# A change to a kernel

A Trainium2 kernel in raw Bass. Each change is traced through the code before it is run; then its result is given, and at the end why.

## The inputs

From the reference program:

~~~python
D_MODEL = 1024
BATCH = 1
SEQ = 1024
DEPTH = 1
CHUNK = 64
D_MIX = D_MODEL
D_MLSTM = D_MIX // 2
D_POOL = D_MIX - D_MLSTM
N_MLSTM_HEADS = 4
HEAD_DIM = D_MLSTM // N_MLSTM_HEADS
POOL_WINDOWS = (2, 4, 8, 16)
N_POOL_GROUPS = len(POOL_WINDOWS)
POOL_GROUP_DIM = D_POOL // N_POOL_GROUPS
CONV_WIDTH = 4
D_FF = 4 * D_MODEL
OFF_Q = 0
OFF_K = OFF_Q + D_MLSTM
OFF_V = OFF_K + D_MLSTM
OFF_G = OFF_V + D_MLSTM
OFF_O = OFF_G + 2 * N_MLSTM_HEADS
OFF_P = OFF_O + D_MLSTM
D_IN = OFF_P + D_POOL
ALPHA = (2.0 * DEPTH) ** 0.25
BETA = (8.0 * DEPTH) ** -0.25
LN_EPS = 1e-5
_first_inputs = first_inputs
_narrow_inputs = first_inputs
N_META = 16
Q_BLOCK = 128
D_CONV = 512
CONV_WIDTH_2 = 31
N_HEADS = 8
QK_NOPE = 64
QK_ROPE = 32
V_HEAD = 64
D_ATTN = N_HEADS * V_HEAD
Q_LORA = 384
KV_LORA = 256
ROPE_THETA = 10000.0
D_MIX_2 = D_CONV + D_ATTN
D_IN_2 = 2 * D_CONV + Q_LORA + KV_LORA + QK_ROPE
D_FF_2 = 2816
FFN_CONV_WIDTH = 3
EPS = 1e-6
NEG = -1e30
D_MIX_3 = 2 * D_MODEL
def setup_inputs(seed=0):
    out = dict(first_inputs(seed))
    for name, value in second_inputs(seed + 1).items():
        if name != "x":
            out[name + "_2"] = value
    for name, value in third_inputs(seed + 2).items():
        if name != "x":
            out[name + "_3"] = value
    return out
def setup_inputs(seed=0):
    import zlib
    import numpy as np
    out = dict(_drawn_inputs(seed))
    spreads = {}
    factors = {}
    for name, (base, spread) in spreads.items():
        noise = np.random.default_rng([zlib.crc32(name.encode()), seed]).standard_normal(out[name].shape)
        drawn = base * np.exp(spread * noise) if base else spread * noise
        out[name] = __import__('jax').numpy.asarray(drawn.astype(out[name].dtype))
    for name, factor in factors.items():
        out[name] = (out[name] * factor).astype(out[name].dtype)
    return out
~~~

## The kernel

This version passes the check below. Parts that the changes do not touch are left out, as marked.

~~~python
from contextlib import ExitStack
import numpy as np
import concourse.bass as bass
from concourse import mybir
P = 128
S = 1024
D = 1024
DC = D // P
META = 16
WIDE = 1044
F32, F32R = mybir.dt.float32, mybir.dt.float32r
ACT, ALU, AX = mybir.ActivationFunctionType, mybir.AluOpType, mybir.AxisListType
# ... lines 13 to 21 left out
H2, QK, NOPE, ROPE = 8, 96, 64, 32
# ... lines 23 to 49 left out
class Lane:
    def __init__(self, e, own):
        self.e, self.own, self.tail, self.seen = e, own, None, {}
    def wait_ge(self, stream, value):
        if self.seen.get(stream.name, 0) < value:
            self.seen[stream.name] = value
            self.e.wait_ge(stream.sem, stream.base + value)
    def settle(self):
        if self.tail is not None:
            self.wait_ge(*self.tail)
# ... lines 60 to 68 left out
    def tt(self, out, a, b, op, inc=None):
        self.mark(self.e.tensor_tensor(out, a, b, op), inc)
    def ts(self, out, a, s1, s2, op0, op1, inc=None):
# ... lines 72 to 75 left out
    def stt(self, out, a, s, b, op0, op1, inc=None):
        self.mark(self.e.scalar_tensor_tensor(out, a, s, b, op0, op1), inc)
    def scan(self, out, a, b, first, op0, op1, inc=None):
        self.mark(self.e.tensor_tensor_scan(out, a, b, first, op0, op1), inc)
    def reduce(self, out, a, op, inc=None, negate=False):
        self.mark(self.e.tensor_reduce(out, a, AX.X, op, negate=negate), inc)
    def reciprocal(self, out, a, inc=None):
        self.mark(self.e.reciprocal(out, a), inc)
    def dcopy(self, out, a, inc=None):
        self.mark(self.e.tensor_copy(out, a), inc)
    def memset(self, out, value, inc=None):
        self.mark(self.e.memset(out, value), inc)
    def act(self, out, a, func, bias=0.0, scale=1.0, accum=None, inc=None):
        if accum is None:
            self.mark(self.e.activation(out, a, func, bias=bias, scale=scale), inc)
        else:
            self.mark(self.e.activation(out, a, func, bias=bias, scale=scale, accum_out=accum), inc)
    def copy(self, out, a, inc=None):
        self.mark(self.e.copy(out, a), inc)
    def mm(self, products, inc, transpose=False):
        for out, lhsT, rhs, start, stop in products:
            if transpose:
                ins = self.e.transpose(out, lhsT, rhs)
            else:
                ins = self.e.matmul(out, lhsT, rhs, start=start, stop=stop, skip_group_check=True)
        self.mark(ins, inc)
# ... lines 102 to 117 left out
class Core:
    def __init__(self, nc, ctx, dram):
        self.nc, self.ctx, self.dram, self.streams, self.totals = nc, ctx, dram, {}, {}
# ... lines 121 to 130 left out
        self.products, self.finished, self.at = {}, [], {}
# ... lines 132 to 135 left out
        self.res = sb("res", [P, DC, WIDE])
# ... lines 137 to 142 left out
        self.ps = ctx.enter_context(nc.psum_tensor("psum", [P, 8, 512], F32))
# ... lines 144 to 154 left out
    def sbuf(self, name, shape, dt=F32, ctx=None):
        return (ctx or self.ctx).enter_context(self.nc.sbuf_tensor(name, shape, dt))
# ... lines 157 to 165 left out
        before = []
# ... lines 167 to 175 left out
        self.products[key] = p
        return p, before
    def view(self, p, rows=slice(0, P)):
        return self.ps[rows, p.first:p.first + p.width, 0:p.cols]
    def product(self, t, key, chunks, hi, lo, pieces, ready, parts=1):
        p, before = self.claim(key, len(pieces), pieces[0][1], parts)
# ... lines 182 to 185 left out
        for i, (t0, m) in enumerate(pieces):
            for k in range(len(chunks)):
# ... lines 188 to 198 left out
                last = i == len(pieces) - 1
# ... lines 200 to 211 left out
        before = []
# ... lines 213 to 219 left out
        self.products[key] = p
# ... lines 221 to 305 left out
        a.act(out, out, ACT.Exp, scale=-0.5, inc=inc)
    def root_newton(self, v, out, scratch, sums, n, eps, inc=None, sums_taken=None):
# ... lines 308 to 313 left out
        v.tt(out, out, scratch, ALU.mult, inc=inc)
# ... lines 315 to 342 left out
        v.tt(x, x, mean, ALU.subtract, inc=self.centred)
# ... lines 344 to 350 left out
        v.stt(x, x, self.k.column(gain, k), root, ALU.mult, ALU.mult, inc=self.scaled)
# ... lines 352 to 354 left out
        v.ts(x, x, self.k.column(shift, k), None, ALU.add, None, inc=self.scaled)
class Mixer1:
# ... lines 357 to 377 left out
        self.q_in, self.k_in, self.q_t, self.k_t = T[3], T[4], T[5], T[6]
        self.v_f, self.v_t, self.m_bc, self.floor, self.prob = T[7], T[8], T[9], T[10], T[11]
# ... lines 380 to 382 left out
        self.size_f, self.softplus, self.rows = s("gate_size"), s("gate_softplus"), s("gate_rows")
# ... lines 384 to 387 left out
        self.score, self.shifted, self.exped = s("scores"), s("weights_shifted"), s("weights_exp")
        self.weighted, self.summed = s("scores_weighted"), s("values_summed")
        self.w_total, self.w_summed = s("weights_total"), s("weights_summed")
        self.size_den, self.copied, self.h_half = s("denominator_size"), s("values_copied"), s("h_half")
# ... lines 392 to 411 left out
        k, products = self.k, []
# ... lines 413 to 447 left out
    def pe_attend(self, t, h, fill):
        k, ps = self.k, self.k.ps
# ... lines 450 to 459 left out
        def scores(i):
            half, j, t0, w = self.BLOCKS_OF[i]
            if i < 2:
                t.wait_ge(self.silu, 2 * h + 1)
                t.wait_ge(self.k_ready, h + 1)
                t.wait_ge(self.spread_out, 4 * h + 3 + i)
            else:
                t.wait_ge(self.weighted, 12 * h + i - 1)
            t.mm([(ps[:, 4 + i % 2, 0:w], self.k_t[:, j * P:(j + 1) * P], self.q_t[:, t0:t0 + w], True, True)], self.score)
# ... lines 469 to 475 left out
        for i, (half, j, t0, w) in enumerate(self.BLOCKS_OF):
# ... lines 477 to 480 left out
            first, last = i in (0, 4), i in (3, 11)
# ... lines 482 to 485 left out
            if first:
                t.wait_ge(self.mixed, h)
                t.wait_ge(self.copied, 2 * h + half)
# ... lines 489 to 502 left out
        k, ps = self.k, self.k.ps
# ... lines 504 to 557 left out
    def act_attend(self, a, h):
        k, ps = self.k, self.k.ps
# ... lines 560 to 568 left out
        def exp(i):
            pr = self.prob[:, (i % 2) * 512:(i % 2) * 512 + self.BLOCKS_OF[i][3]]
            a.wait_ge(self.shifted, 12 * h + i + 1)
# ... lines 572 to 593 left out
    def act(self, a):
        k = self.k
        self.act_at = [0]
        k.cast(a, -2)
        for c in range(8):
            a.wait_ge(self.x_landed[c], 16)
            a.copy(k.x_hi[:, c, 0:S], k.res[:, c, 0:S], inc=self.x_rounded)
            if c == 0:
                k.cast(a, -1)
        k.cast(a, 0)
        e_row = self.work[0:4, 1, 0:S]
        self.act_products(a, "gates")
        a.wait_ge(self.size_f, 1)
        a.act(e_row, e_row, ACT.Exp, scale=-1.0)
        a.settle()
        a.wait_ge(k.ones_set, 1)
        a.act(e_row, e_row, ACT.Ln, bias=k.tiny[0:4, 2:3], inc=self.softplus)
        self.act_products(a, ("head", 0))
        self.act_prepare(a, 0)
        for h in range(H1):
            self.act_attend(a, h)
            self.act_products(a, ("head", h + 1))
            if h + 1 < H1:
                self.act_prepare(a, h + 1)
        a.wait_ge(*k.products["pool", 3].done)
        for i, c in enumerate(self.ORDER):
            if c < 4:
                a.wait_ge(self.mixed, c + 1)
                a.copy(k.x_hi[:, c, 0:S], self.mix[:, c, 0:S], inc=self.m_rounded)
            else:
                g = c - 4
                a.wait_ge(self.pool_mm, g + 1)
                a.act(halves_of(k.x_hi[:, c, 0:S]), k.ps[:, 4 + 2 * (g % 2):6 + 2 * (g % 2), :], ACT.Copy,
                      scale=k.column("pool_scale", g), inc=self.m_rounded)
# ... lines 628 to 642 left out
    def dve_pools(self, v, name):
        k = self.k
        for p in k.since(self.dve_at, name):
# ... lines 646 to 651 left out
            for step in range(g + 1):
# ... lines 653 to 656 left out
                src, dst = dst, (self.k_in if dst is self.q_in else self.q_in)
# ... lines 658 to 661 left out
    def dve_quotient(self, v, h, half):
# ... lines 663 to 672 left out
        v.wait_ge(self.copied, 2 * h + half + 1)
        v.tt(self.hbuf[:, sl], self.m_bc[:, sl], self.floor[:, sl], ALU.mult, inc=self.h_half)
        yield True
    def dve_attend(self, v, h):
        k, ps = self.k, self.k.ps
        self.dve_pools(v, ("attend", h))
        def shift(i):
# ... lines 680 to 684 left out
            v.ts(pr, self.m_bc[:, t0:t0 + w], self.b_cols[:, j, h:h + 1], 0.0, ALU.subtract, ALU.max, inc=self.shifted)
# ... lines 686 to 718 left out
    def dve(self, v):
        k, ps, work = self.k, self.k.ps, self.work
# ... lines 721 to 725 left out
        for c in range(8):
            v.wait_ge(self.x_rounded, c + 1)
            v.tt(k.x_lo[:, c, 0:S], k.res[:, c, 0:S], k.x_hi[:, c, 0:S].bitcast(F32), ALU.subtract, inc=self.x_ready)
# ... lines 729 to 749 left out
        v.tt(B, i_row, A, ALU.subtract, inc=self.rows)
        v.settle()
        v.scan(M, one_row, B, 0.0, ALU.mult, ALU.max, inc=self.rows)
        v.settle()
        v.tt(AM, A, M, ALU.add, inc=self.rows)
# ... lines 755 to 771 left out
class Ffn1:
# ... lines 773 to 775 left out
    def __init__(self, core, mixer, norm):
        self.k, self.mixer, self.norm, s = core, mixer, norm, core.s
        self.kept = ExitStack()
        self.total2 = core.sbuf("squares_2", [P, WIDE], ctx=self.kept)
        with ExitStack() as ctx:
            with ExitStack() as inner:
                self.h_hi = core.sbuf("h1_hi", [P, 6, S], F32R, ctx=inner)
                self.h_lo = core.sbuf("h1_lo", [P, 6, S], F32R, ctx=inner)
                self.tmp = core.sbuf("h1_tmp", [P, 2, S], ctx=inner)
                self.total = core.sbuf("total_1", [P, S], ctx=inner)
            plain = core.sbuf("h1_plain", [P, 2, 6, S], ctx=ctx)
# ... lines 787 to 790 left out
        *self.squares2, self.root_tmp2 = [core.x_plain[:, 1, c, META + 512:META + S] for c in range(4)]
# ... lines 792 to 800 left out
        self.x2_squares = [self.part2[0], self.part2[1]] + [self.total2[:, META + 512 * i:META + 512 * i + 512] for i in range(2)]
    def sp(self, d):
# ... lines 803 to 805 left out
        for i in range(4):
            d.dma(k.res[:, 2 * i:2 * i + 2, META:META + S], dram["x"][2 * i:2 * i + 2].rearrange("k p t -> p k t"), self.x_again[i])
        k.load(d, k.at["norm 2"][0])
        d.wait_ge(*k.products["ff1", FF1 - 1, None].done)
        d.dma(k.res[:, :, 0:META], dram["meta"], self.meta)
        for i in range(2):
# ... lines 812 to 814 left out
            c0, c1 = (0, META + 512) if i == 0 else (META + 512, WIDE)
            d.dma(dram["spill_2"][:, :, c0:c1], k.res[:, :, c0:c1], self.h0_spilled)
    def h_done(self, j):
        return self.event[(j, 1) if j < 4 else (j, None)] + 1
    def pe_out_first(self, t):
        k, m_ready, products = self.k, self.mixer.m_ready, []
        for m in range(3):
# ... lines 822 to 827 left out
            products.append((p, tile))
# ... lines 829 to 842 left out
    def pe_hidden(self, t, j, half):
        pieces = TWO if half is None else TWO[half:half + 1]
        yield from self.k.product(t, ("ff1", j, half), [block_of("w_ff1", c, j * P) for c in range(8)], self.k.hi, self.k.lo, pieces,
                                  lambda c, i: [(self.x1_ready, 8 * (i if half is None else half) + c + 1)])
    def rows_of(self, g):
        return range(4 * g, 4 * g + 4) if g < 6 else range(24, 26) if g == 6 else range(26, 32)
    def pe_project(self, t, g, half=None):
        ks = self.rows_of(g)
        for m in range(8):
            yield from self.k.product(t, ("ff2", g, m, half), [block_of("w_ff2", c, m * P) for c in ks],
                                      lambda c: self.h_hi[:, ks[c] % 6, :], lambda c: self.h_lo[:, ks[c] % 6, :],
                                      TWO if half is None else TWO[half:half + 1], lambda c, i: [(self.h_ready, self.h_done(ks[c]))])
    def pe_norm(self, t, u, squares, fill, n, name):
# ... lines 856 to 858 left out
        self.k.label(("sum " + name, i))
# ... lines 860 to 868 left out
    def pe(self, t):
# ... lines 870 to 899 left out
        t.mm([(k.ps[:, 7, 0:META], k.ones[:, :], self.part2[0][:, META * c:META * c + META], c == 0, c == 7) for c in range(8)],
# ... lines 901 to 904 left out
        k.label(("sum 2", 0))
# ... lines 906 to 924 left out
    def pe_next_square(self, t, half, c):
        n = 8 * half + c
        t.wait_ge(self.x2_square, n + 1)
        t.mm([(self.k.ps[:, 6 + half, :], self.k.ones[:, :], self.x2_squares[n % 4], c == 0, c == 7)], self.x2_summed)
    def act_products(self, a, name):
        k = self.k
        for p in k.since(self.act_at, name):
# ... lines 932 to 936 left out
            r = self.tmp[:, j % 2, :] if half is None else self.tmp[:, j % 2, 512 * half:512 * half + 512]
            h = self.h_hi[:, j % 6, :] if half is None else self.h_hi[:, j % 6, 512 * half:512 * half + 512]
# ... lines 939 to 941 left out
            a.act(halves_of(r) if half is None else r, k.view(p) if half is None else k.ps[:, p.first, 0:512], ACT.Relu, inc=p)
# ... lines 943 to 948 left out
    def act_norm(self, a, u, squares, mean, root, name, eps, apply):
        i, cols = u % 2, slice(512 * (u % 2), 512 * (u % 2) + 512)
        self.norm.act_mean(a, u, mean)
        self.act_products(a, ("sum " + name, i))
# ... lines 953 to 961 left out
    def act(self, a):
# ... lines 963 to 979 left out
        for c in range(8):
            a.act(k.x_hi[:, c, 0:META], k.res[:, c, 0:META], ACT.Copy, scale=k.column("mix_norm_g_2", c), inc=self.edge_rounded)
        a.act(self.part2[0][:, 0:8 * META].rearrange("p (k t) -> p k t", k=8), k.res[:, :, 0:META], ACT.Square, inc=self.edge_square)
        self.act_products(a, "project 7")
        a.wait_ge(self.edge_summed, 1)
        a.copy(self.total2[:, 0:META], k.ps[:, 7, 0:META])
        def apply_2(half, c):
# ... lines 987 to 992 left out
            a.act(k.x_hi[:, c, META + cols.start:META + cols.stop], x, ACT.Copy, scale=k.column("mix_norm_g_2", c), inc=self.x2_rounded)
# ... lines 994 to 996 left out
        self.act_products(a, ("sum 2", 0))
# ... lines 998 to 1015 left out
    def dve_products(self, v, name):
        k = self.k
        for p in k.since(self.dve_at, name):
# ... lines 1019 to 1026 left out
            elif p.key[0] == "ff1":
                _, j, half = p.key
                e = self.event[j, half]
                cols = slice(0, S) if half is None else slice(512 * half, 512 * half + 512)
# ... lines 1031 to 1035 left out
            else:
# ... lines 1037 to 1039 left out
                if half is None:
# ... lines 1041 to 1052 left out
    def dve_norm(self, v, u, mean, root, tmp, name, gain, eps, split):
# ... lines 1054 to 1056 left out
        self.dve_products(v, ("sum " + name, i))
# ... lines 1058 to 1069 left out
    def dve(self, v):
# ... lines 1071 to 1084 left out
        v.memset(k.res[:, :, META + S:WIDE], 0.0)
        for x in (k.x_hi, k.x_lo):
            v.memset(x[:, :, META + S:WIDE].bitcast(F32), 0.0)
        for c in range(8):
            v.wait_ge(self.edge_rounded, c + 1)
            v.stt(k.x_lo[:, c, 0:META], k.res[:, c, 0:META], k.column("mix_norm_g_2", c), k.x_hi[:, c, 0:META].bitcast(F32),
# ... lines 1091 to 1098 left out
        def split_2(half, c):
            real = slice(META + 512 * half, META + 512 * half + 512)
# ... lines 1101 to 1104 left out
        self.dve_products(v, ("sum 2", 0))
# ... lines 1106 to 1131 left out
PIECES2 = [(0, 400, (0, 1, 2, 3)), (400, 384, (4, 5, 6)), (784, 256, (7, 8))]
CHUNKS2 = [(h, p, b) for h in range(H2) for p, (_, _, tiles) in enumerate(PIECES2) for b in range(tiles[-1] + 1)]
A_HEAD = len(CHUNKS2) // H2
class Mixer2:
    TAPS = dict(gate=[(0, 0), (1, 5), (1, 5), (1, 5)], a=(5, 5, 5, 0), row=(4, 5, 4, 5, 5), rot=2, kv=1, q=2)
    ROUND_AT = 8
    SCORE_AT = {10: 3, 11: 8, 12: 2, 13: 7, 14: 1, 15: 6, 16: 4, 17: 5}
    ROW_AT = {17: (0,), 19: (1, 2)}
    SMALL = (0, 4, 8)
    STEPS, LAST_STEP = 91, 140
    def __init__(self, core, ffn):
        self.k, self.ffn, s = core, ffn, core.s
        self.total = ffn.total2
        with ffn.kept, ExitStack() as ctx:
            self.mix = core.sbuf("mix_2", [P, 8, WIDE], ctx=ctx)
            self.u_pad = core.sbuf("u_padded", [P, 4, CONV2 - 1 + WIDE], ctx=ctx)
            work = core.sbuf("work_2", [P, 3, WIDE], ctx=ctx)
# ... lines 1149 to 1161 stand in the diff
        plain = core.x_plain
        self.keys = [plain[:, 1, 5, :], plain[:, 1, 6, :], plain[:, 1, 7, :]]
        self.q_t = [work[:, WIDE * i:WIDE * i + WIDE] for i in range(2)]
        self.keys_r, self.q_r = [core.x_hi[:, 5 + i, :] for i in range(2)], core.x_hi[:, 7, :]
        self.A = [self.u_pad[:, c, 0:WIDE] for c in range(4)]
        self.rope_landed, self.rms_sum, self.rms_guess = s("rope_landed"), s("rms_sum"), s("rms_guess")
        self.gate_sig, self.gate_scaled = s("gate_sigmoid"), s("gate_scaled")
        self.row_square, self.row_total = s("latent_square"), s("latent_total")
        self.part, self.p_rounded, self.p_ready = s("latent_normed"), s("latent_rounded"), s("latent_ready")
        self.heads_set = s("heads_buffers_set")
        self.q_rounded = s("queries_rounded")
        self.scored, self.shifted, self.inverted = s("scores_2"), s("softmax_shift"), s("softmax_inverse")
        self.filled, self.copied = s("ring_bank_filled"), s("ring_bank_copied")
        self.weighed, self.o_copied, self.o_out = s("values_weighed"), s("head_copied"), s("head_out")
# ... lines 1176 to 1180 left out
    def sp(self, d):
# ... lines 1182 to 1186 left out
        d.wait_ge(self.weighed, len(CHUNKS2))
        d.wait_ge(self.o_out, 3 * H2)
        for i in range(4):
            d.dma(k.res[:, 2 * i:2 * i + 2, :], dram["spill_2"][:, 2 * i:2 * i + 2, :], self.h0_back[i])
    def early_taps(self):
        return sum(sum(x) if isinstance(x, tuple) else x for x in (*self.TAPS["gate"], self.TAPS["a"], self.TAPS["row"], self.TAPS["rot"],
# ... lines 1193 to 1196 left out
    def pe_branch(self, t):
# ... lines 1198 to 1200 left out
        for n, summed in enumerate((1, 8, 13)):
            t.wait_ge(self.u_step_v, summed)
            self.u_ring.append([])
            for t0, m in THREE:
                r, bank = self.pe_ring(t)
                t.mm([(k.ps[:, bank, 0:m], k.ones[:, :], self.A[0][:, t0:t0 + m], True, True)], self.filled)
                self.u_ring[n].append(r)
# ... lines 1208 to 1210 left out
    def act_sums(self, a, n, out, scale):
        for r, (t0, m) in zip(self.u_ring[n], THREE):
            a.wait_ge(self.filled, r + 1)
            a.act(out[:, t0:t0 + m], self.k.ps[:, 3 + r % 3, 0:m], ACT.Copy, scale=scale, inc=self.copied)
# ... lines 1215 to 1292 left out
    def act_u_row(self, a, c):
        a.wait_ge(*self.k.products["q2", 7, 2].done)
        a.wait_ge(*self.k.products["keys", 3, 2].done)
# ... lines 1296 to 1300 left out
    def pe_ones(self, t, key, total, stream, value, inc):
        k = self.k
        p, before = k.claim(key, 3, 348)
# ... lines 1304 to 1306 left out
        t.mm(k.ones_of(total, THREE, range(p.first, p.first + 3)), inc)
# ... lines 1308 to 1314 left out
    def pe_first(self, t):
        k, x2_ready, products = self.k, self.ffn.x2_ready, []
        for name, col in (("gate", 512), ("a", 0)):
# ... lines 1318 to 1323 left out
            products.append((p, tile))
# ... lines 1325 to 1343 left out
    def pe_ring(self, t, freed=None):
# ... lines 1345 to 1347 left out
        if freed is None:
            self.copies += 1
            freed = (self.copied, self.copies)
        self.ring_freed.append(freed)
        return r, 3 + r % 3
    def pe_values(self, t):
        k = self.k
        yield from k.moving_product(t, "v2", [("w_ukv_2", c * P, P, [(0, 2 * j * P + 64, 64), (64, (2 * j + 1) * P + 64, 64)])
                                              for c in range(2) for j in range(4)],
                                    [k.x_hi[:, 3 + c, :] for c in range(2)], [k.x_lo[:, 3 + c, :] for c in range(2)],
                                    [0] + [META + n * P for n in range(8)], lambda c: (self.p_ready, c + 1))
    def pe_keys(self, t, j, bank=None):
        k = self.k
        yield from k.product_by_piece(t, ("keys", j), [("w_ukv_2", c * P, P, [(0, 2 * j * P, 64), (64, (2 * j + 1) * P, 64)]) for c in range(2)],
                                      lambda c: k.x_hi[:, 3 + c, :], lambda c: k.x_lo[:, 3 + c, :], THREE, lambda c: [(self.p_ready, c + 1)],
                                      1, bank)
    def pe_queries(self, t, h, bank=None):
        k, c = self.k, h * QK
# ... lines 1366 to 1372 left out
    def first_key(self, i):
        return META + (i - 1) * P if i else 0
    def first_col(self, i):
        return META if i in (4, 8) else 0
    def scores(self, i):
        b, nk = (0 if i > 4 else 2), META + i * P - self.first_col(i)
        return self.k.ps[:, b:b + -(-nk // 512), :].rearrange("p a b -> p (a b)")[:, 0:nk]
    def small_scores(self):
        return self.k.ps[:, 2, 144:144 + 16 * len(self.SMALL)]
    def pe_score(self, t, h, i):
        n, q0 = self.items, self.first_key(i)
        self.items += 1
# ... lines 1385 to 1391 stand in the diff
        if n >= 2:
            t.wait_ge(self.shifted, n - 1)
# ... lines 1394 to 1401 stand in the diff
                         for x, j in enumerate(self.SMALL)]
        t.mm(products, self.scored)
    def pe_row(self, t, h, p):
        r, bank = self.pe_ring(t)
        self.rows[h, p] = r
        t.wait_ge(self.shifted, 8 * h + (8 if p else 5))
        products, c = [], 0
        for i in PIECES2[p][2]:
            w = P if i else META
            column = self.neg_max[:, h % 2, i:i + 1] if i else self.neg_max[:, h % 2, 9:10]
            products.append((self.k.ps[0:1, bank, c:c + w], column, self.ident_r[:, 0:w], True, True))
            c += w
        t.mm(products, self.filled)
    def chunk(self, c):
        h, p, b = CHUNKS2[c]
        t0, m, tiles = PIECES2[p]
        q0 = max(t0, self.first_key(b))
        return slice(0, P if b else META), q0, t0 + m - q0
    def pe_chunk(self, t, c):
        h, p, b = CHUNKS2[c]
        rows, q0, m = self.chunk(c)
        r, bank = self.pe_ring(t)
# ... lines 1424 to 1434 stand in the diff
        c0 = q0 - PIECES2[p][0]
# ... lines 1436 to 1442 stand in the diff
        return 3 * CHUNKS2[c][0] + CHUNKS2[c][1]
    def columns(self, u):
        m = PIECES2[u % 3][1]
        return [(x, min(P, m - x * P)) for x in range(-(-m // P))]
    def pe_column(self, t, u):
        r, bank = self.pe_ring(t, (self.inverted, u + 1))
        self.sums_ring.append(r)
        t.wait_ge(self.o_copied, u + 1)
        raw = self.o_raw[u % 2]
        t.mm([(self.k.ps[0:w, bank, x:x + 1], raw[64:65, x * P:x * P + w], self.k.ident[64:65, 64:65], True, True)
              for x, w in self.columns(u)], self.filled, transpose=True)
    def pe_spread(self, t, u):
        r, bank = self.pe_ring(t, (self.o_out, u + 1))
        self.spread_ring.append(r)
        t.wait_ge(self.inverted, u + 1)
        t.mm([(self.k.ps[0:64, bank, x * P:x * P + w], self.inverse[0:w, u % 2, x:x + 1].broadcast_to([w, 64]), self.k.ident[0:w, 0:w], True, True)
              for x, w in self.columns(u)], self.filled, transpose=True)
    def pe(self, t):
        k = self.k
        self.ring_freed, self.copies, self.items, self.u_ring = [], 0, 0, []
        self.rows, self.chunk_ring, self.sums_ring, self.spread_ring = {}, [], [], []
# ... lines 1464 to 1488 left out
        for c in range(len(CHUNKS2)):
# ... lines 1490 to 1492 left out
            if c + 2 < len(CHUNKS2):
# ... lines 1494 to 1502 left out
            if self.ended(c - 2) is not None:
                self.pe_column(t, self.ended(c - 2))
            if self.ended(c - 4) is not None:
# ... lines 1506 to 1511 left out
        t.wait_ge(self.shifted, 8 * H2)
# ... lines 1513 to 1527 left out
    def rms_parts(self):
        return [(lambda x: halves_of(x[:, META:META + S]), self.k.ps[:, 6:8, :]), (lambda x: x[:, 0:META], self.total[:, 0:META])]
    def act_gate(self, a, c):
        p = self.k.products["gate", c]
        self.k.cast(a, p.tiles)
        if c == 0:
# ... lines 1534 to 1541 left out
            a.act(self.rms[:, 0:META + S], self.rms[:, 0:META + S], ACT.Exp, scale=-0.5, inc=self.rms_guess)
# ... lines 1543 to 1545 left out
        a.act(self.sig, self.sig, ACT.Sigmoid, inc=self.gate_sig)
# ... lines 1547 to 1557 left out
    def act_products(self, a, name):
        k = self.k
        for p in k.since(self.act_at, name):
# ... lines 1561 to 1563 left out
            cols = None if i is None else slice(THREE[i][0], THREE[i][0] + THREE[i][1])
            bank = k.ps[:, p.first, :]
            if kind == "v2":
                rows = slice(0, P if n else META)
                a.wait_ge(self.p_ready, 2)
                a.copy(self.v_t[rows, n, :, 0:64], bank[rows, :].rearrange("p (h c) -> p h c", h=H2), inc=p)
            elif kind == "keys":
                if n:
                    a.wait_ge(self.filled, self.last_chunk(2 * n - 2))
                    a.wait_ge(self.scored, 16 * n)
                for x in range(2):
                    rows = bank[64 * x:64 * x + 64, 0:p.cols]
                    a.act(self.keys[(2 * n + x) % 3][0:64, cols], rows, ACT.Copy, scale=QK ** -0.5)
                    a.act(self.keys_r[x][0:64, cols], rows, ACT.Copy, scale=QK ** -0.5, inc=p if x else None)
            else:
                if n >= 2:
                    a.wait_ge(self.filled, self.last_chunk(n - 2))
                a.copy(self.q_t[n % 2][0:64, cols], bank[0:64, 0:p.cols], inc=p)
        k.cast(a, k.at[name][0])
    def last_chunk(self, h):
        return self.chunk_ring[A_HEAD * h + A_HEAD - 1] + 1
    def act_round(self, a, h):
        for m in range(3):
            a.wait_ge(*self.k.products["q2", h, m].freed)
        a.wait_ge(self.scored, 8 * h)
        a.copy(self.q_r[0:QK, 0:META + S], self.q_t[h % 2][0:QK, 0:META + S], inc=self.q_rounded)
    def act_row(self, a, h, p):
        r, (t0, m, _) = self.rows[h, p], PIECES2[p]
        a.wait_ge(self.filled, r + 1)
        a.copy(self.q_t[h % 2][QK:QK + 1, t0:t0 + m], self.k.ps[0:1, 3 + r % 3, 0:m], inc=self.copied)
    def act_exp(self, a, c):
# ... lines 1595 to 1601 stand in the diff
        a.wait_ge(self.weighed, c + 1)
        a.wait_ge(self.o_out, u - 1)
        a.copy(self.o_raw[u % 2][0:65, 0:m], self.k.ps[0:65, 6, 0:m], inc=self.o_copied)
    def act_o_row(self, a, c):
        k, A = self.k, self.A
        a.wait_ge(self.o_out, 6 * (c + 1))
        a.wait_ge(self.u_step_v, 14)
        a.wait_ge(self.o_total, c - 1)
        a.act(A[2] if c else A[3], self.M[4 + c], ACT.Square, inc=self.o_square)
        a.wait_ge(self.filled, self.last_chunk(H2 - 1))
        a.wait_ge(*k.products["keys", 3, 2].done)
        a.act(k.x_hi[:, 4 + c, :], self.M[4 + c], ACT.Copy, scale=k.column("attn_out_g_2", c), inc=self.m_rounded)
    def act(self, a):
# ... lines 1615 to 1638 left out
        for c in range(len(CHUNKS2)):
            h, s = divmod(c, A_HEAD)
            if c + 2 < len(CHUNKS2):
# ... lines 1642 to 1649 left out
            if self.ended(c) is not None:
# ... lines 1651 to 1661 left out
        for m in range(8):
# ... lines 1663 to 1665 left out
            a.act(self.T[9] if m else self.T[8], k.res[:, m, :], ACT.Square, inc=self.h_square)
# ... lines 1667 to 1670 left out
    def act_out_row(self, a, m):
        k = self.k
        a.wait_ge(*k.products["uo" if m < 4 else "oo", 7].done)
        a.act(k.x_hi[:, m, :], k.res[:, m, :], ACT.Copy, scale=k.column("ffn_norm_g_2", m), inc=self.n_rounded)
# ... lines 1675 to 1679 left out
    def dve_gate(self, v, c, branch):
        k = self.k
        p = k.products["gate", c]
        if c == 0:
            all_of = slice(0, META + S)
            root, scratch = self.rms[:, all_of], self.M[2][:, all_of]
            v.wait_ge(self.rms_guess, 1)
            v.memset(self.rms[:, META + S:WIDE], 1.0)
# ... lines 1688 to 1721 left out
        v.tt(thirds_of(self.T[i]), k.view(p), thirds_of(self.rms), ALU.mult, inc=p)
# ... lines 1723 to 1730 left out
    def dve_rotate_keys(self, v):
# ... lines 1732 to 1741 left out
        v.stt(out[64:96, :], out[64:96, :], QK ** -0.5, self.rms[64:96, :], ALU.mult, ALU.mult)
    def dve_products(self, v, name):
        k = self.k
        for p in k.since(self.dve_at, name):
            if p.key[0] == "q2":
# ... lines 1747 to 1750 left out
                if h >= 2:
                    v.wait_ge(self.filled, self.last_chunk(h - 2))
                v.settle()
                v.tt(parts[64:128, :], k.ps[64:128, p.first, 0:p.cols], self.rope_t[64:128, cols], ALU.mult)
                v.settle()
                v.tt(self.q_t[h % 2][64:96, cols], parts[64:96, :], parts[96:128, :], ALU.add, inc=p)
    def dve_heads(self, v):
        v.settle()
        for keys in self.keys:
            v.dcopy(keys[64:96, :], self.k_rot[64:96, :], inc=self.heads_set)
            v.memset(keys[96:97, :], 1.0, inc=self.heads_set)
        for keys in self.keys_r:
# ... lines 1763 to 1773 stand in the diff
        to = self.neg_max[:, h % 2, :]
# ... lines 1775 to 1785 stand in the diff
        r = self.sums_ring[u]
        v.wait_ge(self.filled, r + 1)
        if u >= 2:
            v.wait_ge(self.filled, self.spread_ring[u - 2] + 1)
        whole = [x for x, w in self.columns(u) if w == P]
        for x, w in self.columns(u):
            if w < P:
                v.reciprocal(self.inverse[0:w, u % 2, x:x + 1], self.k.ps[0:w, 3 + r % 3, x:x + 1])
        v.reciprocal(self.inverse[:, u % 2, 0:len(whole)], self.k.ps[:, 3 + r % 3, 0:len(whole)], inc=self.inverted)
    def dve_head_out(self, v, u):
        r, (t0, m, _), h = self.spread_ring[u], PIECES2[u % 3], u // 3
        rows = slice(64 * (h % 2), 64 * (h % 2) + 64)
        v.wait_ge(self.filled, r + 1)
# ... lines 1799 to 1808 left out
    def dve_out_row(self, v, m):
        k = self.k
        v.wait_ge(self.n_rounded, m + 1)
        v.stt(k.x_lo[:, m, :], k.res[:, m, :], k.column("ffn_norm_g_2", m), k.x_hi[:, m, :].bitcast(F32), ALU.mult, ALU.subtract,
              inc=self.n_ready)
    def dve(self, v):
# ... lines 1815 to 1844 left out
        for c in range(len(CHUNKS2)):
# ... lines 1846 to 1851 left out
            if self.ended(c - 2) is not None:
                self.dve_inverse(v, self.ended(c - 2))
            if self.ended(c - 4) is not None:
# ... lines 1855 to 1862 left out
        for m in range(8):
            p, x = k.products["uo", m], k.res[:, m, :]
# ... lines 1865 to 1868 left out
        for m in range(8):
            p, x = k.products["oo", m], k.res[:, m, :]
# ... lines 1871 to 1883 left out
class Ffn2:
    RING = 5
    def __init__(self, core, mixer):
        self.k, self.mixer, s = core, mixer, core.s
        with ExitStack() as ctx:
            self.h_hi = core.sbuf("h2_hi", [P, self.RING, S], F32R, ctx=ctx)
            self.h_lo = core.sbuf("h2_lo", [P, self.RING, S], F32R, ctx=ctx)
            self.up = core.sbuf("up_2", [P, 2, S + 2], ctx=ctx)
            self.conv = core.sbuf("up_conv_2", [P, 2, S], ctx=ctx)
            self.rms = core.sbuf("ffn_rms", [P, WIDE], ctx=ctx)
            self.gains = core.sbuf("gains_3", [P, 8], ctx=ctx)
# ... lines 1895 to 1899 left out
        for ks in [list(range(0, 2))] + [list(range(g, g + 4)) for g in range(2, FF2, 4)]:
            ahead = min(ks[-1] + 2, FF2)
            self.groups.append((list(range(done, ahead)), ks))
# ... lines 1903 to 1906 left out
    def pe(self, t):
        k = self.k
        for g, (js, ks) in enumerate(self.groups):
# ... lines 1910 to 1913 left out
            last = g == len(self.groups) - 1
            if last:
                self.pe_first_two(t, g, ks)
            for m in range(2 if last else 0, 8):
# ... lines 1918 to 1922 left out
        t.mm(k.ones_of(self.conv[:, 0, :], TWO, (4, 5)), self.moments)
        t.mm(k.ones_of(self.conv[:, 1, :], TWO, (6, 7)), self.moments)
    def pe_first_two(self, t, g, ks):
        k, products = self.k, []
# ... lines 1927 to 1930 left out
        for m in range(2):
# ... lines 1932 to 1934 left out
            products.append(p)
# ... lines 1936 to 1943 left out
    def act(self, a):
        k = self.k
        a.wait_ge(self.mixer.n_ready, 8)
        a.wait_ge(self.mixer.rms_sum, 4)
        k.root_guess(a, thirds_of(self.rms[:, :]), k.view(k.products["h rms",]), D, EPS, self.guess)
        for g, (js, ks) in enumerate(self.groups):
            last = g == len(self.groups) - 1
            for j in js:
                for i in range(2):
                    k.cast(a, k.products["up", j, i].tiles)
                a.wait_ge(self.convolved, j + 1)
                a.act(self.conv[:, 0, :], self.conv[:, 0, :], ACT.Silu, inc=self.silu)
                a.wait_ge(self.gated, j + 1)
                if j >= self.RING:
                    a.wait_ge(*k.products["down", self.group_of[j - self.RING], 7].done)
                a.copy(self.h_hi[:, j % self.RING, :], self.conv[:, 0, :], inc=self.h_rounded)
            for m in range(8):
                k.cast(a, k.products["down", g, m].tiles)
                if last:
                    x = k.real(m)
                    a.wait_ge(self.h_ready, FF2)
                    a.wait_ge(*k.products["down", g, m].freed)
                    a.wait_ge(self.total, 2 * (m - 1))
                    a.act(self.up[:, 0, 0:S] if m else self.conv[:, 0, :], x, ACT.Square, inc=self.square)
                    a.act(self.up[:, 1, 0:S] if m else self.conv[:, 1, :], x, ACT.Square, scale=k.column("final_norm_g_2", m), inc=self.square)
                    a.wait_ge(*k.products["up", FF2 - 1, 1].done)
                    a.act(k.x_hi[:, m, 0:S], x, ACT.Copy, scale=self.gains[:, m:m + 1], inc=self.x3_rounded)
    def dve(self, v):
# ... lines 1972 to 1978 left out
        for g, (js, ks) in enumerate(self.groups):
            last = g == len(self.groups) - 1
            for j in js:
                for i in range(2):
# ... lines 1983 to 1987 left out
                    v.tt(thirds_of(up), k.view(p), thirds_of(self.rms[:, META - 2:META + S]), ALU.mult, inc=p)
# ... lines 1989 to 2005 left out
            for m in range(8):
                if m < 7:
                    add(m + 1)
                if not last:
# ... lines 2010 to 2018 left out
class Mixer3:
    FILL_V, FILL_NORM, FILL_SGU, FILL_FIRST, FILL_STEP, FILL_ROOT = 4, 2, 4, 3, 2, 10
    SCALE, TAU = P ** -0.5, 1.0 / 16.0
    def __init__(self, core, ffn, norm):
# ... lines 2023 to 2025 left out
        with ExitStack() as ctx:
            self.mix = core.sbuf("mix_3", [P, 8, S], ctx=ctx)
            work = core.sbuf("work_3", [P, 7, S], ctx=ctx)
            self.w_a2 = core.sbuf("w_a2", [16, 4, P], ctx=ctx)
            self.pair = core.sbuf("pair_scores", [P, 2, P], ctx=ctx)
            self.ends = core.sbuf("chunk_decay", [P, 16], ctx=ctx)
            self.states = core.sbuf("states", [P, 4, 256], ctx=ctx)
        self.M = [self.mix[:, i, :] for i in range(8)]
        self.W = W = [work[:, i, :] for i in range(7)]
        self.T = T = [core.res[:, i, 0:S] for i in range(8)]
# ... lines 2036 to 2058 left out
    def sp(self, d):
# ... lines 2060 to 2063 left out
        d.dma(dram["spill_3"][:, :, 0:S], k.res[:, :, META:META + S], self.spilled)
# ... lines 2065 to 2091 left out
    def pe_turn(self, t, src, nth):
        ps = self.k.ps
        for half in range(2):
            t.wait_ge(self.turned_out, 2 * nth + half - 1)
            t.mm([(ps[:, 6 + half, n * P:(n + 1) * P], src[:, (4 * half + n) * P:(4 * half + n + 1) * P], self.k.ident[:, :], True, True)
                  for n in range(4)], self.turned, transpose=True)
    def pe_sgu(self, t):
        k, ps = self.k, self.k.ps
# ... lines 2100 to 2106 left out
        k.label("v3 sum")
# ... lines 2108 to 2117 left out
        for g in range(8):
            vt = self.vt[g % 2]
            for half in range(2):
                t.wait_ge(self.v_normed, 8 * half + g + 1)
                t.wait_ge(self.vt_ready, 2 * g + half - 1)
                t.mm([(ps[:, 6 + half, i * P:(i + 1) * P], self.M[g][:, (4 * half + i) * P:(4 * half + i + 1) * P], k.ident[:, :], True, True)
# ... lines 2124 to 2128 left out
            t.mm([(ps[:, 4 + n // 4, (n % 4) * P:(n % 4 + 1) * P], vt[:, n * P:(n + 1) * P], self.w_s[:, g, :], True, True) for n in range(8)],
# ... lines 2130 to 2133 left out
    def pe_update(self, t, h, c):
        ps, n, rows = self.k.ps, c // 2, slice(64 * (c % 2), 64 * (c % 2) + 64)
# ... lines 2136 to 2139 left out
        t.mm([(ps[:, 7, i * P:(i + 1) * P], self.kd_tok[rows, n * P:(n + 1) * P], v[rows, n * P:(n + 1) * P], True, True)
              for i, v in enumerate(self.v)], self.kv)
    def pe_scores(self, t, h, n):
# ... lines 2143 to 2147 left out
        t.mm([(self.k.ps[:, 4 + n % ahead, 0:P], self.ke[:, cols], self.qe[:, cols], True, True)], self.score)
    def state_of(self, c):
        return self.states[:, c % 4, :]
    def pe_gla(self, t):
        k, ps = self.k, self.k.ps
        drain(self.pe_next_head(t, 0))
        k.label(("next", 0))
        for h in range(H3):
# ... lines 2156 to 2165 left out
            t.mm([(ps[:, 4 + i, :], self.w_a2[:, h, :], self.lr[0:16, i * 512:(i + 1) * 512], True, True) for i in range(2)], self.gate_mm)
# ... lines 2167 to 2176 left out
            k.label(("scores", h))
            for n in range(8):
# ... lines 2179 to 2183 left out
                for i, v in enumerate(self.v):
                    o = i * P
                    products.append((ps[:, 6, o:o + P], v[:, cols], self.pair[:, n % 2, :], True, False))
                    if n:
                        products.append((ps[:, 6, o:o + 64], self.state_of(2 * n)[:, o:o + P], self.qb[:, n * P:n * P + 64], False, False))
                    products.append((ps[:, 6, o + 64:o + P], self.state_of(2 * n + 1)[:, o:o + P], self.qb[:, n * P + 64:(n + 1) * P], False, True))
# ... lines 2190 to 2194 left out
                t.mm(products, self.o_mm)
# ... lines 2196 to 2204 left out
            if h == 3:
                advance(fill, 8)
                self.pe_half_sum(t, 1)
                k.label("last sum")
# ... lines 2209 to 2212 left out
            t.mm(k.ones_of(self.ke, TWO, (4, 5)), self.o_sum)
# ... lines 2214 to 2217 left out
    def pe_half_sum(self, t, i):
        t.wait_ge(self.o_total, 4 + i)
        t.wait_ge(self.b_out, 8 * i)
        t.mm([(self.k.ps[:, 5, :], self.k.ones[:, :], self.lr[:, 0:512], True, True)], self.o_sum)
# ... lines 2222 to 2240 left out
    def act_sgu(self, a):
        k, ps = self.k, self.k.ps
        self.act_products(a, "v3")
        for u in (4, 5):
            self.norm.act_mean(a, u, self.mean[:, 512 * (u - 4):512 * (u - 3)])
            if u == 4:
                self.act_products(a, "v3 sum")
# ... lines 2248 to 2265 left out
    def act_gla(self, a):
        k, ps = self.k, self.k.ps
        self.act_products(a, ("next", 0))
        for h in range(H3):
# ... lines 2270 to 2272 left out
            a.act(self.e_t, self.e_t, ACT.Exp, scale=-1.0)
# ... lines 2274 to 2276 left out
            a.act(self.ends[:, :], self.chunks(self.b_t)[:, :, CHUNK - 1:CHUNK].rearrange("p c l -> p (c l)"), ACT.Exp, scale=self.TAU)
            a.wait_ge(self.less, h + 1)
            a.act(self.e_t, self.kd, ACT.Exp, scale=self.TAU, inc=self.grown)
            a.act(self.ke, self.kd, ACT.Exp, scale=-self.TAU, inc=self.grown)
            a.act(self.qb, self.b_t, ACT.Exp, scale=self.TAU, inc=self.grown)
# ... lines 2282 to 2339 left out
    def act(self, a):
        k, ps = self.k, self.k.ps
        self.act_at, self.activated = [k.at["ffn 2"][1]], {}
        k.cast(a, k.at["ffn 2"][0])
        a.wait_ge(self.ffn.moments, 2)
        k.root_guess(a, halves_of(self.rms), ps[:, 4:6, :], D, EPS, self.guess)
        a.wait_ge(self.scale_ready, 1)
        k.root_guess(a, self.rms2, self.tmp, D, EPS, self.guess)
        self.act_sgu(a)
        self.act_gla(a)
# ... lines 2350 to 2390 left out
        k, ps = self.k, self.k.ps
# ... lines 2392 to 2426 left out
        ps = self.k.ps
# ... lines 2428 to 2443 left out
        k, ps = self.k, self.k.ps
# ... lines 2445 to 2553 left out
        k, ps = self.k, self.k.ps
# ... lines 2555 to 2569 left out
class Out3:
    A_ROWS = [2, 3, 4, 0, 1, 5, 6, 7]
    ROWS = [0, 1, 2, 3, 4, 5, 10, 11, 6, 7, 12, 8, 9, 13, 14, 15]
    def __init__(self, core, mixer, out):
        self.k, self.mixer, self.out, s = core, mixer, out, core.s
        with ExitStack() as ctx:
# ... lines 2576 to 2579 left out
            last = core.sbuf("last_scratch", [P, 2, 512], ctx=ctx)
# ... lines 2581 to 2585 left out
        self.copied, self.square, self.added, self.summed = s("y_copied"), s("y_square"), s("y_total"), s("y_summed")
# ... lines 2587 to 2636 left out
        k, products = self.k, []
# ... lines 2638 to 2705 left out
    def act(self, a):
        k = self.k
        self.act_at = [k.at["last sum"][1]]
        k.cast(a, k.at["mix 3"][0])
        self.act_products(a, "half 3")
        a.wait_ge(self.summed, 1)
        k.root_guess(a, self.root(0)[0], k.ps[:, 6, :], D, EPS, self.guess)
        self.act_products(a, "rest 3")
        for c in range(8):
            self.act_products(a, ("post", c))
        self.act_products(a, "end")
        a.wait_ge(self.summed, 2)
        k.root_guess(a, self.root(1)[0], k.ps[:, 7, :], D, EPS, self.guess)
# ... lines 2719 to 2749 left out
    ctx = ExitStack()
    with ctx:
        core = Core(nc, ctx, dram)
# ... lines 2753 to 2789 left out
    for i, (name, row, rows, cols) in enumerate(blocks):
        src = inputs[name][0]
        for to, start, n in cols:
# ... lines 2793 to 2837 left out
~~~

## The check

Each version is built for the chip and then run in the instruction-level simulator with its race detector on. The run must end, and the outputs must be finite and agree with the reference within bounds. A version can fail by a data race, a semaphore race, a deadlock, NaN or inf, wrong values, a read of memory that it has not written, or a refusal by the build. The simulator fills memory that was never written with NaN and refuses most reads of bytes that still belong to an earlier tile. The race detector takes semaphore waits and drains, with what follows from them, as order. Queue order serves between TensorE's matmuls and transposes, except in the row-tile case below; on another engine it does not order a compute instruction's write after an earlier compute instruction's read, whatever the distance. It also counts as data races, when nothing orders them, two engines on one PSUM bank and 32-partition quadrant, reads included; two matmuls from different row tiles of one tiling mode into one bank and quadrant; and two Pool instructions in which different Q7 cores both read or both write the same 16 partitions, the cores being counted from each operand's start partition. A wait on an engine's compute instruction covers its earlier compute instructions. Most reads of SBUF or PSUM bytes last written under another tensor's name are refused, padding included.

## Change 1, to the kernel above

~~~diff
--- before.py
+++ after.py
@@ -1149,13 +1149,14 @@
             self.neg_max = core.sbuf("softmax_shift_columns", [P, 2, 12], F32R, ctx=ctx)
             self.ident_r = core.sbuf("identity_rounded", [P, P], F32R, ctx=ctx)
             self.inverse = core.sbuf("softmax_inverse_columns", [P, 2, 4], ctx=ctx)
-            self.mask = core.sbuf("chunk_mask", [1, 2 * P], F32R, ctx=ctx)
+            self.own_max = core.sbuf("own_chunk_shift", [P, 9], ctx=ctx)
         self.M = [self.mix[:, i, :] for i in range(8)]
         self.T = T = [core.res[:, i, :] for i in range(8)] + [work[:, i, :] for i in range(3)] + [self.total[:, :]]
         self.rms, self.comp_total, self.sig = T[8], T[9], T[10]
         self.k_rot, self.rope_t = self.M[6], self.M[7]
         res, work = core.res[:, :, :].rearrange("p a b -> p (a b)"), work[:, :, :].rearrange("p a b -> p (a b)")
         self.probs = [res[:, 400 * i:400 * i + 400] for i in range(4)]
+        self.diagonal_probs = [res[:, 2400 + 400 * i:2800 + 400 * i] for i in range(3)]
         self.o_raw = [res[:, 1600 + 400 * i:2000 + 400 * i] for i in range(2)]
         self.v_t = res[:, 3672:8352].rearrange("p (n h c) -> p n h c", n=9, h=H2)
         self.rot_parts = work[:, 2688:3036]
@@ -1385,7 +1386,7 @@
         if n == 0:
             for m in range(9):
                 t.wait_ge(*self.k.products["v2", m].freed)
-            t.wait_ge(self.heads_set, 12)
+            t.wait_ge(self.heads_set, 13)
         for m in range(3):
             t.wait_ge(*self.k.products["keys", h // 2, m].freed)
         t.wait_ge(self.q_rounded, h + 1)
@@ -1394,8 +1395,7 @@
         out, q, keys, k0 = self.scores(i), self.q_r, self.keys_r[h % 2], self.first_col(i)
         nk = META + i * P - k0
         edges = sorted({0, nk} | {e for e in (512,) if e < nk})
-        products = [(out[:, c:e], q[0:QK, q0:q0 + P], keys[0:QK, k0 + c:k0 + e], True, e < nk) for c, e in zip(edges, edges[1:])]
-        products.append((out[:, nk - 64:nk], self.mask[0:1, 0:P], self.mask[0:1, P + 64:2 * P], False, True))
+        products = [(out[:, c:e], q[0:QK, q0:q0 + P], keys[0:QK, k0 + c:k0 + e], True, True) for c, e in zip(edges, edges[1:])]
         if i == 1:
             small = self.small_scores()
             products += [(small[:, 16 * x:16 * x + 16], q[0:QK, self.first_key(j):self.first_key(j) + P], keys[0:QK, 0:META], True, True)
@@ -1424,11 +1424,13 @@
         self.chunk_ring.append(r)
         t.wait_ge(*self.ring_freed[self.rows[h, p]])
         k0, out = self.first_key(b), self.k.ps[rows, bank, 0:m]
-        diagonal = b > 0 and b in PIECES2[p][2]
-        products = [(out, self.keys[h % 3][0:QK + 1, k0:k0 + rows.stop], self.q_t[h % 2][0:QK + 1, q0:q0 + m], True, not diagonal)]
-        if diagonal:
-            products.append((out[:, 0:P], self.mask[0:1, P:2 * P], self.mask[0:1, 0:P], False, True))
-        t.mm(products, self.filled)
+        t.mm([(out, self.keys[h % 3][0:QK + 1, k0:k0 + rows.stop], self.q_t[h % 2][0:QK + 1, q0:q0 + m], True, True)], self.filled)
+    def diagonal(self, c):
+        b = lambda x: CHUNKS2[x][2] > 0 and CHUNKS2[x][2] in PIECES2[CHUNKS2[x][1]][2]
+        return sum(b(x) for x in range(c)) if b(c) else None
+    def probs_of(self, c):
+        n = self.diagonal(c)
+        return self.probs[c % 4] if n is None else self.diagonal_probs[n % 3]
     def pe_weigh(self, t, c):
         h, p, b = CHUNKS2[c]
         rows, q0, m = self.chunk(c)
@@ -1436,7 +1438,7 @@
         t.wait_ge(*self.ring_freed[self.chunk_ring[c]])
         if b == 0:
             t.wait_ge(self.o_copied, 3 * h + p)
-        t.mm([(self.k.ps[0:65, 6, c0:c0 + m], self.v_t[rows, b, h, :], self.probs[c % 4][rows, 0:m], b == 0, b == PIECES2[p][2][-1])], self.weighed)
+        t.mm([(self.k.ps[0:65, 6, c0:c0 + m], self.v_t[rows, b, h, :], self.probs_of(c)[rows, 0:m], b == 0, b == PIECES2[p][2][-1])], self.weighed)
     def ended(self, c):
         if c < 0 or CHUNKS2[c][2] != PIECES2[CHUNKS2[c][1]][2][-1]:
             return None
@@ -1595,7 +1597,12 @@
         r, (rows, _, m) = self.chunk_ring[c], self.chunk(c)
         a.wait_ge(self.filled, r + 1)
         a.wait_ge(self.weighed, c - 3)
-        a.act(self.probs[c % 4][rows, 0:m], self.k.ps[rows, 3 + r % 3, 0:m], ACT.Exp, inc=self.copied)
+        probs, scores = self.probs_of(c), self.k.ps[:, 3 + r % 3, :]
+        if self.diagonal(c) is None:
+            a.act(probs[rows, 0:m], scores[rows, 0:m], ACT.Exp, inc=self.copied)
+        else:
+            a.act(probs[0:64, 0:64], scores[0:64, 0:64], ACT.Exp)
+            a.act(probs[:, 64:m], scores[:, 64:m], ACT.Exp, inc=self.copied)
     def act_head_copy(self, a, c):
         u = self.ended(c)
         m = PIECES2[u % 3][1]
@@ -1763,11 +1770,9 @@
             v.dcopy(keys[64:96, :], self.k_rot[64:96, :], inc=self.heads_set)
         v.dcopy(self.ident_r[:, :], self.k.ident[:, :], inc=self.heads_set)
         v.memset(self.v_t[:, :, :, 64:65], 1.0, inc=self.heads_set)
-        mask = self.mask[0:1, :].bitcast(F32)
-        v.memset(mask, 0.0)
-        v.settle()
-        v.memset(mask[:, 0:64], -1e30, inc=self.heads_set)
-        v.memset(mask[:, P + 64:2 * P], 1.0, inc=self.heads_set)
+        v.settle()
+        for probs in self.diagonal_probs:
+            v.memset(probs[64:P, 0:64], 0.0, inc=self.heads_set)
         v.memset(self.mix[:, 4:8, META + S:WIDE], 0.0)
     def dve_max(self, v, n):
         h, i = n // 8, list(self.SCORE_AT.values())[n % 8]
@@ -1775,11 +1780,17 @@
         if h >= 2:
             v.wait_ge(self.filled, self.rows[h - 2, 2] + 1)
         v.wait_ge(self.scored, n + 1)
-        last = n % 8 == 7
-        v.reduce(to[:, i:i + 1], self.scores(i), ALU.max, inc=None if last or i == 1 else self.shifted, negate=True)
+        last, own = n % 8 == 7, self.own_max[64:P, :]
+        seen = META + i * P - self.first_col(i) - 64
+        v.reduce(to[:, i:i + 1], self.scores(i)[:, 0:seen], ALU.max, negate=True)
+        v.reduce(own[:, i:i + 1], self.scores(i)[64:P, seen:seen + 64], ALU.max, inc=None if last or i == 1 else self.shifted, negate=True)
         if i == 1:
-            v.reduce(to[:, 9:12], self.small_scores().rearrange("p (n k) -> p n k", n=3), ALU.max, inc=self.shifted, negate=True)
+            v.reduce(to[:, 9:12], self.small_scores().rearrange("p (n k) -> p n k", n=3), ALU.max, negate=True)
+            v.settle()
+            v.tt(to[64:P, 1:4], to[64:P, 1:4].bitcast(F32), own[:, 1:4], ALU.min, inc=self.shifted)
         if last:
+            v.settle()
+            v.tt(to[64:P, 4:9], to[64:P, 4:9].bitcast(F32), own[:, 4:9], ALU.min)
             v.settle()
             v.tt(to[:, 4:9:4], to[:, 4:9:4].bitcast(F32), to[:, 10:12].bitcast(F32), ALU.min, inc=self.shifted)
     def dve_inverse(self, v, u):
~~~

### Trace

1. Hunks in order.
   - `__init__`: `mask` [1, 256] F32R goes (1024 bytes per partition); `own_max` [P, 9] F32 comes (36 bytes). `diagonal_probs` = res columns 2400..3600 in three slots.
   - `pe_score`: `heads_set` 12 becomes 13; the mask matmul goes and every product is its own group.
   - `pe_chunk`: mask matmul goes; new `diagonal` and `probs_of`.
   - `pe_weigh`: reads `self.probs_of(c)`.
   - `act_exp`: two activations for a diagonal chunk.
   - `dve_heads`: mask memsets go; a `settle` and three zero memsets come.
   - `dve_max`: the reduce is split into `seen` columns for all rows and the last 64 columns for rows 64..127; `ALU.min` merges come at i == 1 and at the last item.

2. What the old mask did. In `pe_chunk` the stationary half `mask[P:2P]` was 0 for keys 0..63 and 1 for 64..127, and the moving half was -1e30 for queries 0..63. The masked block was therefore rows 64:P, columns 0:64. The new code never exponentiates that block and keeps zeros there. Does the block always begin at column 0? q0 = max(t0, first_key(b)): b=1: 16, m=384; b=3: 272, m=128; b=4: 400, m=384; b=6: 656, m=128; b=7: 784, m=256; b=8: 912, m=128. Each diagonal q0 equals first_key(b), so the place is right. m ≤ 384 fits in 400 columns, and m ≥ 128 keeps `64:m` non-empty.

3. Do the zeros survive? ACT writes `probs[0:64, 0:64]` and `probs[:, 64:m]`; neither touches rows 64..127 of columns 0..63. The slots end at 3600; `v_t` starts at 3672, and `o_raw` ends at 2400. `probs` ends at 1600. No overlap among these views.

4. Slot reuse. ACT waits `self.weighed, c - 3`, so chunks up to c-4 are weighed. Diagonal chunks in head 0 are c = 1, 2, 3, 8, 9, 10, 18, 19; in head 1, 21, 22, 23, 28, 29, 30, 38, 39. Three diagonals apart: 8-1=7, 18-8=10, 19-9=10, 21-10=11, 22-18=4, 23-19=4, 28-21=7. For c=22 the wait is weighed ≥ 19, which covers chunk 18; for c=23 it is ≥ 20, which covers chunk 19. The smallest distance is exactly enough. The pattern repeats each head because `diagonal` counts over all chunks. The ordinary ring of four still has distance 4 or more.

5. Increments of `copied`. The first diagonal activation has no inc, the second has `inc=self.copied`; one per ring entry remains, as `self.copies += 1` counts. PE waits on the second, and the check says a wait on an instruction covers earlier ones. Both activations write disjoint bytes and only read PSUM, so they need no order between them.

6. `heads_set`. The three `keys` give 6, the two `keys_r` give 2, ident_r 1, v_t 1: ten, and the old two mask memsets made 12. Three zero memsets make 13, which is the new wait. PE waits 13 before the first score, so every later `pe_weigh` read of the zeros is ordered, and ACT's later writes too, since they wait on `filled` from PE after it. A different wait on `heads_set` could stand in left-out lines; none is printed.

7. Is anything live in res 2400..3600 when `dve_heads` clears it? The flat range lies in T[2] (2088..3132) and T[3] (3132..4176). `v_t` already receives a memset in the same method, over T[3] onward, so T[3] is dead there. T[2] is less clear: `act_products` waits `p_ready` 2 before writing v_t, which suggests two latent rows are done first and others later. The lines that call `dve_heads` and that normalise the latents are left out, so this cannot be settled. `v.settle()` stands in front of the new memsets and orders DVE's own earlier reads of T[2]. During attention, no whole row T[0]..T[7] is free, since `probs`, `o_raw` and `v_t` occupy parts of each; a row-wide scratch there would already clash.

8. End of life. SP reloads res after `weighed` reaches all chunks and `o_out` 24. The last probability reads are those weighings, and the memsets and exponentials precede them through PE's waits. Closed.

9. `dve_max` values. For i=1, nk=144 and seen=80; for i=4, nk=512 and seen=448; for i=8, nk=1024 and seen=960. Rows 0..63 should see all but the last 64 keys, and rows 64..127 all of them. Negated maxima merged by `min` give that. The old mask hid the last 64 keys for queries 0..63, the same set.

10. Are the merged `own` columns all written? The SCORE_AT order is 3, 8, 2, 7, 1, 6, 4, 5. At i=1 columns 3, 2, 1 exist, as `own[:, 1:4]` needs. At the last item columns 8, 7, 6, 4, 5 exist, as `own[:, 4:9]` needs. Column 0 is never read. Only rows 64:P are read, and only those are written.

11. Hazards on DVE. The Trainium skill's Vector engine page warns that DRAIN does not make a same-engine read-after-write safe. At i=1 a `v.settle()` precedes the `tt`; at the last item one precedes each `tt`. Does the next head overwrite `own[:, 3:4]` before a read ends? The i=1 read is settled by the last item's settles, and the 4:9 read by the second of them, before the next head's first reduce. `neg_max` alternates by h % 2, so its earlier reads are settled in the head between; PE's reads are covered by `self.rows[h - 2, 2] + 1`.

12. `shifted` counts. Items 3, 8, 2, 7 give one each on the `own` reduce; i=1 gives one on its `tt`, the fifth; 6 and 4 give one each; the last `tt` gives the eighth. `pe_row` waits 8h+5 for columns 9, 1, 2, 3, all final by then, and 8h+8 for the rest. PE's wait `n - 1` frees a score bank only after both reduces have read it. No cycle arises, because no wait is added toward a later item.

13. Legality. The merge inputs `to[64:P]` and `own` both start at partition 64, the same quadrant, as the Vector page asks. `own` reduces PSUM rows 64:P into SBUF rows 64:P. The `to` input is bitcast to F32, and the output keeps F32R as in the final merge. `own_max` has rows 64..127, allocated at full P. The zero memset on F32 res starts at partition 64. SBUF use falls.

14. PSUM flags. Each score product starts its own group in its own bank; in bank 2 the small products use columns 144..191 and nothing accumulates afterward, so the bit clearing of another `first_mm` loses nothing. With one matmul per chunk, start and stop both True are right.

15. Values. The shift bounds every allowed score of a query, so exponentials stay at or below about 1; the skipped block cannot overflow. The sums in row 64 of the weighing take exact zeros, equal to exp(-1e30).

16. Weighing: the counts, the ring distance of exactly four, the split maxima and the settles all agree. The riskiest new access is the zero memset in T[2], only partly closed by `v.settle()` and by PE's `heads_set` 13; a race or damaged latents would follow if `dve_heads` came before T[2]'s last use. No printed line shows that, so a pass is the forecast.

Verdict before the run: it passes the check (chance of passing: 80 in 100).

### Result

The version passed the check. It also gave the right result on a Trainium2 chip.

## Why change 1 passed

A near version failed with a data race:

~~~text
RaceCondition: Single-core race (core 0)
WRITE(mix_2) without proper synchronization with prior op READ(mix_2) which is DVE instruction #761, but this WRITE is only synchronized with DVE instructions through #753.
Prior Instruction I-22441 : DVE TensorCopy out=[dt.float32r@x_hi_set+540792:[[8352, 32], [1, 1044]]] in=[dt.float32@mix_2_set+540792:[[8352, 32], [1, 1044]]]  update:S[heads_buffers_set]++1
Current Instruction I-22447 : DVE Memset out=[dt.float32@mix_2_set+5216:[[8352, 128], [1044, 4], [1, 4]]] mode=Const constant=0  update:S[dve_steps]++1
~~~

From that version to this one:

~~~diff
--- before.py
+++ after.py
@@ -1771,4 +1771,5 @@
         v.dcopy(self.ident_r[:, :], self.k.ident[:, :], inc=self.heads_set)
         v.memset(self.v_t[:, :, :, 64:65], 1.0, inc=self.heads_set)
+        v.settle()
         for probs in self.diagonal_probs:
             v.memset(probs[64:P, 0:64], 0.0, inc=self.heads_set)
~~~

`v.settle()` in `dve_heads` orders more than the new zero memsets. The method copies `self.k_rot[64:96, :]`, which is `M[6]`, into `keys_r`. It ends with `v.memset(self.mix[:, 4:8, META + S:WIDE], 0.0)`, which overwrites columns 1040 to 1043 of `M[4]` to `M[7]`. That is a write after a read on one engine. The check's stated rule, confirmed by the message, is that queue order does not order such a pair outside TensorE.

The near version differs only by the missing `v.settle()`. Its message names DVE #761, whose input offset 540792 is 64 × 8352 + 6 × 1044, row 64 of `M[6]`. Its output is `keys_r[1]`. The memset at 5216 is 4 × 1044 + 1040, and DVE was synchronised only through #753. In the kernel before the change, the settle between the two stages of mask memsets protected this pair. The rewrite removes that block, and the settle before the `diagonal_probs` loop takes its place.

The remaining changes hold as well. The zeros stay in a block that `act_exp` never writes, slot reuse is never nearer than four chunks against `a.wait_ge(self.weighed, c - 3)`, and `heads_set` reaches 13.

The trace in hindsight. The forecast was right, but the riskiest place was missed. Steps 4, 6, 11 and 12 carry most of the pass: distances 7, 10, 11 and 4, thirteen increments, settles before each `tt`, and eight `shifted` per head all recount. Step 7 credits the `v.settle()` with ordering reads of T[2] and never follows it to the `mix` memset. The removed mask block's settle, which had guarded that write, is not traced either. Step 7 rested on left-out lines about T[2]'s last use. The pass settles that doubt for the simulator, along with step 6's doubt about another wait on `heads_set`. Step 16 names the zero memset as the riskiest access, whereas the near run failed on the `mix` memset.

To carry over. When a change deletes a block that contains a drain or settle, list every later write on that engine, unchanged ones included, and check which earlier reads of the same bytes the deleted wait had ordered.
